# A change to a kernel

A Trainium2 kernel in Tile for eight cores. Each change is traced through the code before it is run; then its result is given, and at the end why.

## The reference

~~~python
import math
import jax, jax.numpy as jnp
from jax import lax
import numpy as np
D_MODEL = 1024
BATCH = 1
SEQ = 1024
DEPTH = 1
DEC_BATCH = 1
DEC_SEQ = 1024
PAST_LEN = 128
MIX_W = D_MODEL
POOL_W = MIX_W // 2
N_POOL = 4
POOL_GROUP = POOL_W // N_POOL
POOL_WINDOWS = (2, 4, 8, 16)
HEAD_DIM = 64
N_HEADS = (MIX_W - POOL_W) // HEAD_DIM
N_KV = 2
GROUP = N_HEADS // N_KV
Q_W = N_HEADS * HEAD_DIM
KV_W = N_KV * HEAD_DIM
IN_W = POOL_W + Q_W + 2 * KV_W
AX_DIM = HEAD_DIM // 2
ROPE_THETA = 10000.0
GRID_W = 64
Q_BLOCK = 128
D_FF = ((8 * D_MODEL // 3 + 255) // 256) * 256
PLE_DIM = 256
EPS = 1e-6
kernel_name = "hybrid_pool_gqa_axial_encoder"
def rms_norm(x, g):
    xf = x.astype(jnp.float32)
    y = xf * lax.rsqrt(jnp.mean(xf * xf, axis=-1, keepdims=True) + EPS)
    return (y * g.astype(jnp.float32)).astype(x.dtype)
def axial_rope_tables(seq):
    rows = seq // GRID_W
    row = jnp.repeat(jnp.arange(rows, dtype=jnp.float32), GRID_W)
    col = jnp.tile(jnp.arange(GRID_W, dtype=jnp.float32), rows)
    inv = 1.0 / (ROPE_THETA ** (jnp.arange(0, AX_DIM, 2, dtype=jnp.float32) / AX_DIM))
    ang = jnp.concatenate([row[:, None] * inv, col[:, None] * inv], axis=-1)
    return jnp.cos(ang), jnp.sin(ang)
def apply_rope(x, cos, sin):
    xf = x.astype(jnp.float32).reshape(*x.shape[:-1], HEAD_DIM // 2, 2)
    x0, x1 = xf[..., 0], xf[..., 1]
    c = cos[None, :, None, :]
    s = sin[None, :, None, :]
    out = jnp.stack([x0 * c - x1 * s, x0 * s + x1 * c], axis=-1)
    return out.reshape(x.shape).astype(x.dtype)
def pool_mixer(u, pool_w, pool_scale):
    B, S, _ = u.shape
    uf = u.astype(jnp.float32).reshape(B, S, N_POOL, POOL_GROUP)
    cs = jnp.concatenate([jnp.zeros((B, 1, N_POOL, POOL_GROUP), jnp.float32),
                          jnp.cumsum(uf, axis=1)], axis=1)
    t = jnp.arange(S)
    outs = []
    for g, w in enumerate(POOL_WINDOWS):
        lo = jnp.clip(t - w // 2, 0, S - 1)
        hi = jnp.clip(t + (w - 1 - w // 2), 0, S - 1)
        win = cs[:, hi + 1, g] - cs[:, lo, g]
        cnt = (hi - lo + 1).astype(jnp.float32)[None, :, None]
        outs.append(win / cnt - uf[:, :, g])
    m = jnp.stack(outs, axis=2).astype(u.dtype)
    y = jnp.einsum('bsgc,gcd->bsgd', m, pool_w)
    return y.reshape(B, S, POOL_W) * pool_scale
def block_attention(q, k, v):
    B, S, _, _ = q.shape
    nblk = S // Q_BLOCK
    scale = 1.0 / math.sqrt(HEAD_DIM)
    qb = q.reshape(B, nblk, Q_BLOCK, N_KV, GROUP, HEAD_DIM).transpose(1, 0, 2, 3, 4, 5)
    def one_block(qblk):
        s = jnp.einsum('bqkgd,bskd->bkgqs', qblk, k, preferred_element_type=jnp.float32) * scale
        p = jax.nn.softmax(s, axis=-1).astype(v.dtype)
        return jnp.einsum('bkgqs,bskd->bqkgd', p, v)
    o = lax.map(one_block, qb)
    return o.transpose(1, 0, 2, 3, 4, 5).reshape(B, S, Q_W)
def encoder_layer(x, p, ln_mix_pre, ln_mix_post, w_in, pool_w, pool_scale, q_norm, k_norm, w_out,
                  ln_ffn_pre, ln_ffn_post, w_gate, w_up, w_down, w_ple_proj, w_ple_gate, b_ple_gate):
    B, S, _ = x.shape
    cos, sin = axial_rope_tables(S)
    h = rms_norm(x, ln_mix_pre)
    z = h @ w_in
    u = z[..., :POOL_W]
    q = z[..., POOL_W:POOL_W + Q_W].reshape(B, S, N_HEADS, HEAD_DIM)
    k = z[..., POOL_W + Q_W:POOL_W + Q_W + KV_W].reshape(B, S, N_KV, HEAD_DIM)
    v = z[..., POOL_W + Q_W + KV_W:].reshape(B, S, N_KV, HEAD_DIM)
    pool_out = pool_mixer(u, pool_w, pool_scale)
    q = apply_rope(rms_norm(q, q_norm), cos, sin)
    k = apply_rope(rms_norm(k, k_norm), cos, sin)
    attn_out = block_attention(q, k, v)
    mix = jnp.concatenate([pool_out, attn_out], axis=-1) @ w_out
    x = x + rms_norm(mix, ln_mix_post)
    h = rms_norm(x, ln_ffn_pre)
    f = (jax.nn.silu(h @ w_gate) * (h @ w_up)) @ w_down
    x = x + rms_norm(f, ln_ffn_post)
    e = p @ w_ple_proj
    g = jax.nn.sigmoid((x @ w_ple_gate + b_ple_gate).astype(jnp.float32)).astype(x.dtype)
    return x + e * g
def setup_float32(seed: int = 0) -> dict:
    key = jax.random.key(0)
    ks = jax.random.split(key, 24)
    f32 = jnp.float32
    def nrm(k, shape, scale):
        return jax.random.normal(k, shape, f32) * scale
    def gain(k, shape):
        return 1.0 + 0.05 * jax.random.normal(k, shape, f32)
    return {
        "x_prompt": nrm(ks[0], (BATCH, SEQ, D_MODEL), 1.0),
        "x_sample": nrm(ks[1], (DEC_BATCH, DEC_SEQ, D_MODEL), 1.0),
        "p_prompt": nrm(ks[2], (DEPTH, BATCH, SEQ, PLE_DIM), 1.0),
        "p_sample": nrm(ks[3], (DEPTH, DEC_BATCH, DEC_SEQ, PLE_DIM), 1.0),
        "ln_mix_pre": gain(ks[4], (DEPTH, D_MODEL)),
        "ln_mix_post": gain(ks[5], (DEPTH, D_MODEL)),
        "w_in": nrm(ks[6], (DEPTH, D_MODEL, IN_W), D_MODEL ** -0.5),
        "pool_w": nrm(ks[7], (DEPTH, N_POOL, POOL_GROUP, POOL_GROUP), POOL_GROUP ** -0.5),
        "pool_scale": gain(ks[8], (DEPTH, POOL_W)),
        "q_norm": gain(ks[9], (DEPTH, HEAD_DIM)),
        "k_norm": gain(ks[10], (DEPTH, HEAD_DIM)),
        "w_out": nrm(ks[11], (DEPTH, MIX_W, D_MODEL), MIX_W ** -0.5),
        "ln_ffn_pre": gain(ks[12], (DEPTH, D_MODEL)),
        "ln_ffn_post": gain(ks[13], (DEPTH, D_MODEL)),
        "w_gate": nrm(ks[14], (DEPTH, D_MODEL, D_FF), D_MODEL ** -0.5),
        "w_up": nrm(ks[15], (DEPTH, D_MODEL, D_FF), D_MODEL ** -0.5),
        "w_down": nrm(ks[16], (DEPTH, D_FF, D_MODEL), D_FF ** -0.5),
        "w_ple_proj": nrm(ks[17], (DEPTH, PLE_DIM, D_MODEL), PLE_DIM ** -0.5),
        "w_ple_gate": nrm(ks[18], (DEPTH, D_MODEL, D_MODEL), D_MODEL ** -0.5),
        "b_ple_gate": nrm(ks[19], (DEPTH, D_MODEL), 0.02),
    }
def reference_float32(x_prompt, x_sample, p_prompt, p_sample, ln_mix_pre, ln_mix_post, w_in, pool_w, pool_scale,
              q_norm, k_norm, w_out, ln_ffn_pre, ln_ffn_post, w_gate, w_up, w_down,
              w_ple_proj, w_ple_gate, b_ple_gate):
    def trunk(x, p):
        for i in range(DEPTH):
            x = encoder_layer(x, p[i], ln_mix_pre[i], ln_mix_post[i], w_in[i], pool_w[i], pool_scale[i],
                              q_norm[i], k_norm[i], w_out[i], ln_ffn_pre[i], ln_ffn_post[i],
                              w_gate[i], w_up[i], w_down[i], w_ple_proj[i], w_ple_gate[i], b_ple_gate[i])
        return x
    y_prompt = trunk(x_prompt, p_prompt)
    y_sample = trunk(x_sample, p_sample)
    return (y_prompt, y_sample)
_drawn_inputs = setup_float32
def setup_float32(seed=0):
    import zlib
    import numpy as np
    out = dict(_drawn_inputs(seed))
    spreads = {}
    factors = {'q_norm': 8.0, 'k_norm': 8.0, 'b_ple_gate': 29.053}
    for name, (base, spread) in spreads.items():
        noise = np.random.default_rng([zlib.crc32(name.encode()), seed]).standard_normal(out[name].shape)
        drawn = base * np.exp(spread * noise) if base else spread * noise
        out[name] = __import__('jax').numpy.asarray(drawn.astype(out[name].dtype))
    for name, factor in factors.items():
        out[name] = (out[name] * factor).astype(out[name].dtype)
    return out
def setup_inputs():
    return {k: jnp.asarray(v).astype(jnp.bfloat16) for k, v in setup_float32(0).items()}
def reference(**inputs):
    out = reference_float32(**{k: v.astype(jnp.float32) for k, v in inputs.items()})
    return jax.tree.map(lambda v: v.astype(jnp.bfloat16), out)
~~~

## The kernel

This version passes the check below. Parts that the changes do not touch are left out, as marked.

~~~python
import contextlib
import types
import numpy as np
import concourse.bass as bass
import concourse.tile as tile
from concourse import mybir
from concourse.libnrt import PhysicalAddress, get_dma_mask_from_physical, logical_to_physical_core_id
from concourse.libnrt import TRN2_NUM_CORES_PER_NODE as NODE
BF = mybir.dt.bfloat16
F16 = mybir.dt.float16
F32 = mybir.dt.float32
ALU = mybir.AluOpType
ACT = mybir.ActivationFunctionType
AX = mybir.AxisListType
_SHARD = ("core_a", "core_b", "hbm")
EPS = 1e-6
WINDOWS = (2, 4, 8, 16)
MSCALE = 256.0
def input_shard_spec():
    return {
        "p_prompt": (None, None, _SHARD, None),
        "p_sample": (None, None, _SHARD, None),
    }
def _tables():
# ... lines 25 to 27 left out
    inv = (1.0 / (np.float32(10000.0) ** (np.arange(0, 32, 2, dtype=np.float32) / np.float32(32)))).astype(np.float32)
    ang = np.concatenate([row[:, None] * inv, col[:, None] * inv], axis=-1).astype(np.float32)
    c, s = np.cos(ang), np.sin(ang)
    rope = np.zeros((1024, 128), np.float32)
# ... lines 32 to 37 left out
    for g, w in enumerate(WINDOWS):
        lo = np.clip(t - w // 2, 0, 1023)
        hi = np.clip(t + (w - 1 - w // 2), 0, 1023)
        cnt[:, g, :] = (1.0 / (hi - lo + 1)).reshape(8, 128)
    mask = np.ones((8, 32), np.float32)
    mask[0, 0:8] = 0
    mask[0, 16:24] = 0
# ... lines 45 to 47 left out
def _route(logical, node_id_4):
    phys = [logical_to_physical_core_id(lg, node_id_4, trn_type="TRN2") for lg in (logical, logical - logical % 8)]
    return phys[1], get_dma_mask_from_physical(*phys)
def routes(arm):
    lg, node = arm.logical % NODE, arm.node_id_4
    first = lg - lg % 8
    total = sum(bin(_route(first + r, node)[1]).count("1") for r in range(1, 8))
    return (*_route(lg, node), total)
SAME_ARMS = [_route(lg, 0) for lg in range(NODE)] == [_route(lg, 1) for lg in range(NODE)]
def kernel(tc, ins, outs):
# ... lines 58 to 63 left out
    id16_d = nc.inline_tensor(np.eye(128, dtype=np.float16), name="ident_tab")
    xs = [ins["x_prompt"], ins["x_sample"]]
    ps = [ins["p_prompt"], ins["p_sample"]]
    w_in, w_out = ins["w_in"][0], ins["w_out"][0]
    w_gate, w_up, w_down = ins["w_gate"][0], ins["w_up"][0], ins["w_down"][0]
    w_pg, w_pp = ins["w_ple_gate"][0], ins["w_ple_proj"][0]
    ET = mybir.EngineType
    with contextlib.ExitStack() as stack, (
        tc.sbuf_pool(name="wr", bufs=8)) as wr, (
        tc.sbuf_pool(name="cst", bufs=1)) as cst, (
        tc.sbuf_pool(name="act", bufs=1)) as act, (
        tc.sbuf_pool(name="tmp", bufs=2)) as tmp, (
        tc.psum_pool(name="ps", bufs=1)) as ps_pool, (
        tc.manual_schedule(engines={ET.PE, ET.SP, ET.Activation, ET.DVE, ET.Pool})):
        ph1 = stack.enter_context(contextlib.ExitStack())
        p1 = ph1.enter_context(tc.sbuf_pool(name="p1", bufs=1))
        def pbank(shape, dt=F32, tag="st", bufs=3):
            return ps_pool.tile(shape, dt, name="ps_" + tag, tag=tag, bufs=bufs)
        phS = stack.enter_context(contextlib.ExitStack())
        psS = phS.enter_context(tc.psum_pool(name="psS", bufs=1))
        def pbig(shape, dt=F32):
            return psS.tile(shape, dt, name="ps_s", tag="s", bufs=2)
        w_in_r = w_in.rearrange("(ko p) n -> p ko n", p=128)
        wkv = wr.tile([128, 4096], BF, name="wr", tag="wr")[:, 0:2048].rearrange("p (a n) -> p a n", n=256)
        nc.scalar.dma_start(out=wkv[:, 0:4, :], in_=w_in_r[:, 0:4, 1024:1280])
        id16 = cst.tile([128, 128], F16, name="id16")
        nc.gpsimd.dma_start(out=id16[:], in_=id16_d[:, :])
        g8 = cst.tile([8, 3, 128], BF, name="g8")
        nc.gpsimd.dma_start(out=g8[:, 0, :], in_=ins["ln_mix_pre"][0].rearrange("(a b) -> a b", a=8))
        pid = nc.partition_id()
        warm = cst.tile([128, 512], BF, name="warm")
        nc.vector.memset(warm[:], 0.0)
        bple = cst.tile([128, 1024], BF, name="bple")
        nc.gpsimd.memset(bple[:], 0.0)
        wps = pbig([128, 2, 512])
        for i in range(8):
            nc.tensor.matmul(wps[:, 0, :], lhsT=warm[:, 0:128], rhs=warm[:], start=True, stop=True)
        nc.scalar.preload_act_table(ACT.Exp)
        x_sb = act.tile([128, 2, 1024], BF, name="x_sb")
        for t in range(2):
            nc.sync.dma_start(out=x_sb[:, t, :], in_=xs[t][0, bass.ds(pid * 128, 128), :])
        nc.sync.dma_start(out=wkv[:, 4:8, :], in_=w_in_r[:, 4:8, 1024:1280])
        qkn = cst.tile([128, 2, 64], BF, name="qkn")
        nc.scalar.dma_start(out=qkn[:, 0, :], in_=ins["k_norm"][0].partition_broadcast(128))
        rope = cst.tile([128, 128], F32, name="rope")
        nc.scalar.dma_start(out=rope[:], in_=rope_d[bass.ds(pid * 128, 128), :])
        xh_sb = tmp.tile([128, 1024], BF, name="xh_sb", tag="h", bufs=2)[0:32, :]
# ... lines 111 to 113 left out
        for t in range(2):
            nc.gpsimd.dma_start(out=xh_sb[t * 16:t * 16 + 8, :], in_=xs[t][0, bass.ds(left, 8), :])
            nc.gpsimd.dma_start(out=xh_sb[t * 16 + 8:t * 16 + 16, :], in_=xs[t][0, bass.ds(right, 8), :])
        hmask = cst.tile([32, 1], F32, name="hmask")
        nc.gpsimd.dma_start(out=hmask[:], in_=mask_d[bass.ds(pid * 32, 32), :])
        def wtile(src, ncols, pool=None, bufs=None):
            pool = pool or wr
            t_ = pool.tile([128, 4096], BF, name="wr", tag="wr")
            v = t_[:, 0:src.shape[1] * ncols].rearrange("p (a n) -> p a n", n=ncols)
            d = nc.sync.dma_start(out=v, in_=src)
            return v, d
        kaug = p1.tile([65, 8, 2, 2, 128], F16, name="kaug")
        icnt = p1.tile([128, 4, 128], F16, name="icnt")
        nc.sync.dma_start(out=qkn[:, 1, :], in_=ins["q_norm"][0].partition_broadcast(128))
        wq = wr.tile([128, 4096], BF, name="wr", tag="wr").rearrange("p (a n) -> p a n", n=512)
        for q in range(4):
            nc.sync.dma_start(out=wq[:, 2 * q:2 * q + 2, :], in_=w_in_r[:, 2 * q:2 * q + 2, 512:1024])
        nc.sync.dma_start(out=kaug[64:65].rearrange("o r g t k -> o (r g t k)"), in_=ones_d[:, :])
        p_sb = p1.tile([128, 2, 256], BF, name="p_sb")
        nc.sync.dma_start(out=g8[:, 1, :], in_=ins["ln_ffn_pre"][0].rearrange("(a b) -> a b", a=8))
        nc.sync.dma_start(out=g8[0:4, 2, :], in_=ins["pool_scale"][0].rearrange("(a b) -> a b", a=4))
        wu, _ = wtile(w_in_r[:, :, 0:512], 512)
        ones = cst.tile([128, 128], F16, name="ones")
        nc.vector.memset(ones[:], 1.0)
        mhalf = cst.tile([128, 8], F32, name="mhalf")
        nc.vector.memset(mhalf[:], -0.5)
        vaug = p1.tile([128, 8, 2, 2, 65], BF, name="vaug")
        mine_v = p1.tile([128, 2, 2, 65], BF, name="mine_v")
        nc.vector.memset(mine_v[:, :, :, 64:65], 1.0)
        negid = cst.tile([128, 128], BF, name="negid")
        nc.vector.tensor_scalar(out=negid[:], in0=id16[:], scalar1=-1.0 / MSCALE, scalar2=None, op0=ALU.mult)
        idb = cst.tile([128, 128], BF, name="idb")
        nc.vector.tensor_copy(idb[:], id16[:])
        def vtile():
            return tmp.tile([128, 16], F32, name="var", tag="var", bufs=4)
        def sstile():
            return tmp.tile([128, 2], F32, name="ss", tag="ss", bufs=6)
        def square(src, acc, parts=128):
            junk = tmp.tile([128, 1024], BF, name="junk", tag="junk", bufs=1)[0:parts, 0:src.free_size()]
            nc.scalar.activation(junk, src, ACT.Square, accum_out=acc)
        def power(v, parts=128, n=1):
            r = tmp.tile([128, 8], F32, name="rstd", tag="rstd", bufs=6)[0:parts, 0:n]
            nc.gpsimd.tensor_tensor(out=r, in0=v, in1=mhalf[0:parts, 0:n], op=ALU.pow)
            return r
        def mean_eps(ss, eps):
            v = vtile()
            nc.vector.tensor_scalar(out=v[:, 0:1], in0=ss[:, 0:1], scalar1=1.0 / 1024, scalar2=eps, op0=ALU.mult, op1=ALU.add)
            nc.vector.scalar_tensor_tensor(out=v[:, 1:2], in0=ss[:, 1:2], scalar=1.0 / 1024, in1=v[:, 0:1], op0=ALU.mult, op1=ALU.add)
            return v[:, 1:2]
        hT = p1.tile([128, 8, 2, 144], F16, name="hT")
        gT = cst.tile([128, 3, 8], F32, name="gT")
        def gain_ps(i, n):
            pg8 = pbank([128, n], BF)
            nc.tensor.transpose(pg8[:], g8[0:n, i, :], idb[0:n, 0:n])
            return pg8
        def x_T(t):
            pt = [pbank([128, 4, 128], BF) for _ in range(2)]
            for k in range(8):
                nc.tensor.transpose(pt[k // 4][:, k % 4, :], x_sb[:, t, k * 128:(k + 1) * 128], idb[:])
            for hf in range(2):
                ks = slice(hf * 4, hf * 4 + 4)
                if hf and not t:
                    for k in range(4, 8):
                        nc.scalar.activation(hT[:, k, t, 8:136], pt[1][:, k - 4, :], ACT.Copy, scale=gT[:, 0, k:k + 1])
                else:
                    nc.vector.tensor_tensor(out=hT[:, ks, t, 8:136], in0=pt[hf][:], in1=gT[:, 0, ks].unsqueeze(2).to_broadcast([128, 4, 128]), op=ALU.mult)
        nc.vector.tensor_copy(gT[:, 0, :], gain_ps(0, 8)[:])
# ... lines 181 to 185 left out
        def table(i, sc):
            C = cst.tile([128, 64], F32, name=f"C{i}")
            S = cst.tile([128, 64], F32, name=f"S{i}")
            gn = qkn[:, i, :]
            nc.vector.scalar_tensor_tensor(out=C[:], in0=gn, scalar=sc, in1=rope[:, 0:64], op0=ALU.mult, op1=ALU.mult)
            gp = gn.rearrange("p (i two) -> p i two", two=2)
            Sv = S[:].rearrange("p (i two) -> p i two", two=2)
            rv = rope[:, 64:128].rearrange("p (i two) -> p i two", two=2)
            for a in range(2):
                nc.vector.scalar_tensor_tensor(out=Sv[:, :, a], in0=gp[:, :, 1 - a], scalar=sc, in1=rv[:, :, a], op0=ALU.mult, op1=ALU.mult)
            return C, S
        tab_k = table(0, 1.0)
        tab_q = table(1, 0.125)
        epsx = cst.tile([128, 2], F32, name="epsx")
        vx = vtile()[:, 0:2]
        nc.vector.tensor_scalar(out=vx, in0=ssx[:], scalar1=1.0 / 1024, scalar2=EPS, op0=ALU.mult, op1=ALU.add)
        nc.vector.tensor_scalar(out=epsx[:], in0=vx, scalar1=EPS, scalar2=None, op0=ALU.mult)
        rx = power(vx, n=2)
        scratch = []
        for _ in range(2):
            a = p1.tile([128, 4, 2, 144], F32, name="a", tag="a", bufs=2)
            flat = a[:].rearrange("p g t e -> p (g t e)")
            scratch += [flat[:, i * 256:(i + 1) * 256] for i in range(4)]
        def rtile(n):
            if n == 256 and scratch:
                return scratch.pop(0)
            return tmp.tile([128, 512], F32, name="t2k", tag="t2k", bufs=5)[:, 0:n]
        def rope_square(src, na, nb):
            n = na * nb
            sq = rtile(n * 64)
            nc.scalar.activation(sq[:, 0:n * 64].rearrange("p (a b d) -> p a b d", a=na, d=64), src, ACT.Square)
            return sq
        def rope_norm(src, sq, nb, tab, eps, out):
            V = nc.vector
            C, S = tab
# ... lines 221 to 223 left out
            ss = tmp.tile([128, 16], F32, name="ssh", tag="ssh", bufs=3)
# ... lines 225 to 227 left out
            def v4(t_):
                return t_.rearrange("p (a b d) -> p a b d", a=2, d=64)
            def h4(ap, a):
                return ap.rearrange("p a b (i two) -> p a b i two", two=2)[:, :, :, :, a]
            def bc(ap, shape):
                return ap.unsqueeze(1).unsqueeze(1).to_broadcast(shape)
            def red():
                V.tensor_reduce(out=ss[:, 0:n], in_=sq[:, 0:n * 64].rearrange("p (h d) -> p h d", d=64), axis=AX.X, op=ALU.add)
            def var():
                V.scalar_tensor_tensor(out=v.rearrange("p (a b) -> p a b", a=2), in0=ss[:, 0:n].rearrange("p (a b) -> p a b", a=2),
                                       scalar=1.0 / 64, in1=eps.unsqueeze(2).to_broadcast([128, 2, nb]), op0=ALU.mult, op1=ALU.add)
            def pw():
                st.y = power(v, n=n)
            def cos():
                V.tensor_tensor(out=v4(t1), in0=src, in1=bc(C[:], sh), op=ALU.mult)
            def sin(a):
                V.tensor_tensor(out=h4(v4(t2), a), in0=h4(src, 1 - a), in1=bc(S2[:, :, a], [128, 2, nb, 32]), op=ALU.mult)
            def add():
                V.tensor_tensor(out=t1, in0=t1, in1=t2, op=ALU.add)
            def fin():
                V.tensor_tensor(out=out, in0=v4(t1), in1=st.y.rearrange("p (a b) -> p a b", a=2).unsqueeze(3).to_broadcast(sh), op=ALU.mult)
            st.red, st.var, st.pw, st.cos, st.sin, st.add, st.fin = red, var, pw, cos, sin, add, fin
            return st
        GB = [list(range(8))]
        mine_k = p1.tile([128, 2, 128], F16, name="mine_k")
        mine_ka = p1.tile([64, 2, 2, 128], F16, name="mine_ka")
        every = p1.tile([128, 8, 2, 128], F16, name="every")
        ccs = contextlib.ExitStack()
        cc = ccs.enter_context(tc.collective(replica_groups=GB, shared_outs=[every[:], kaug[0:64], vaug[:]], sems=3))
# ... lines 257 to 260 left out
        kro = tmp.tile([128, 2, 2, 64], F16, name="kro", tag="kro", bufs=1)
# ... lines 262 to 264 left out
        qT = p1.tile([128, 2, 4, 128], F16, name="qT")
        qaug = p1.tile([65, 2, 2, 2, 2, 128], F16, name="qaug")
        pqs = [None, None]
        def q_half(h, ks):
            for k in ks:
                nc.tensor.matmul(pq0[h][:, 0, 0:256].rearrange("p (g c) -> p g c", g=2), lhsT=hT[:, k, 0, 8:136],
                                 rhs=wq[:, k, :].rearrange("p (g h c) -> p g h c", g=2, h=2)[:, :, h, :], start=(k == 0), stop=(k == 7))
        def q_proj(t, k0, k1):
            if k0 == 0:
                pqs[t] = pbank([128, 512])
            for k in range(k0, k1):
                nc.tensor.matmul(pqs[t][:], lhsT=hT[:, k, t, 8:136], rhs=wq[:, k, :], start=(k == 0), stop=(k == 7))
        def rope_norm_pool(src, sq):
            G = nc.gpsimd
            C, S = tab_q
            S2 = S[:].rearrange("p (i two) -> p i two", two=2)
            qro = tmp.tile([128, 4, 2, 64], F16, name="qro", tag="qro", bufs=2)
            t1 = tmp.tile([128, 512], F32, name="t1", tag="t2k", bufs=5)
            t2 = tmp.tile([128, 512], F32, name="t2", tag="t2k", bufs=5)
            def v3(t_):
                return t_[:].rearrange("p (h d) -> p h d", d=64)
            def h3(t_, a):
                return t_[:].rearrange("p (h i two) -> p h i two", two=2, i=32)[:, :, :, a]
# ... lines 288 to 292 left out
            ss = tmp.tile([128, 16], F32, name="ssh", tag="ssh", bufs=3)
# ... lines 294 to 299 left out
        def q_transpose(t, qro, j0, j1):
            pqt = pbank([128, j1 - j0, 128], F16)
            for j in range(j0, j1):
                nc.tensor.transpose(pqt[:, j - j0, :], qro[:, j, :, :].rearrange("p g d -> p (g d)"), id16[:])
            nc.scalar.copy(qT[:, t, j0:j1, :], pqt[:])
        def q_aug(t, eng):
            for g in range(2):
                eng(qaug[0:64, t, :, g, :, :], qT[g * 64:(g + 1) * 64, t, :, :].rearrange("p (h j) k -> p h j k", h=2))
# ... lines 308 to 313 left out
        qro0 = tmp.tile([128, 4, 2, 64], F16, name="qro", tag="qro", bufs=2)
# ... lines 315 to 342 left out
        def halo_T(ks):
            for k in ks:
                nc.scalar.activation(hT[:, k, :, :].rearrange("p t (s e) -> p t s e", e=8)[:, :, ::17, :], ph[:, k, :].rearrange("p (t s e) -> p t s e", t=2, s=2), ACT.Copy, scale=gT[:, 0, k:k + 1])
        halo_T(range(1))
        q_proj(1, 0, 2)
        pk = pbank([128, 2, 128], F16, tag="o", bufs=1)
        for t in range(2):
            nc.tensor.transpose(pk[:, t, :], kro[:, t, :, :].rearrange("p g d -> p (g d)"), id16[:])
        pka = pbank([128, 2, 2, 128], F16)
        for g in range(2):
            for t in range(2):
                nc.tensor.transpose(pka[0:64, g, t, :], kro[:, t, g, :], id16[:])
        nc.scalar.copy(mine_k[:], pk[:])
        nc.scalar.copy(mine_ka[:], pka[0:64])
        vh = vtile()[0:32, 0:1]
        nc.vector.tensor_scalar(out=vh, in0=ssh, scalar1=1.0 / 1024, scalar2=EPS, op0=ALU.mult, op1=ALU.add)
        ue = p1.tile([128, 4, 288], F32, name="ue")
        rb = p1.tile([128, 2, 144], F32, name="rb")
        inc = cc.remote_dma_broadcast_einops(every[:].rearrange("p r t k -> p r (t k)"), mine_k[:].rearrange("p t k -> p (t k)"), remote_sem=cc.sems[0], repeat="R p f -> S p R f")
        inc = cc.remote_dma_broadcast_einops(kaug[0:64].rearrange("p r g t k -> p r (g t k)"), mine_ka[:].rearrange("p g t k -> p (g t k)"), remote_sem=cc.sems[1], repeat="R p f -> S p R f")
        inc = cc.remote_dma_broadcast_einops(vaug[:].rearrange("p r t g d -> p r (t g d)"), mine_v[:].rearrange("p t g d -> p (t g d)"), remote_sem=cc.sems[2], repeat="R p f -> S p R f")
        trigger = cc.last_trigger
        q_proj(1, 2, 8)
        halo_T(range(1, 8))
# ... lines 367 to 370 left out
        rq[1].sin(1)
        rq[1].add()
        rq[1].fin()
        rh = power(vh, 32)
        rhm = tmp.tile([32, 1], F32, name="rhm", tag="rhm", bufs=1)
        dg = p1.tile([128, 3, 128], F16, name="dg")
        q_transpose(0, qro0, 0, 2)
        qs1 = tmp.tile([128, 512], F32, name="qs1", tag="t2k", bufs=5)
        nc.scalar.copy(qs1[:], pqs[1][:])
        qsq1 = rope_square(pqs[1][:].rearrange("p (a h d) -> p a h d", a=1, d=64), 1, 8)
        for t in range(2):
            nc.scalar.activation(dg[:, t, :], id16[:], ACT.Copy, scale=rx[:, t:t + 1])
        nc.vector.tensor_tensor(out=rhm[:], in0=rh, in1=hmask[:], op=ALU.mult)
        q1_rest = rope_norm_pool(qs1, qsq1)
        q1 = next(q1_rest)
        pT = act.tile([128, 2, 2, 128], BF, name="pT")
        nc.scalar.activation(dg[0:32, 2, 0:32], id16[0:32, 0:32], ACT.Copy, scale=rhm[:])
        def u_proj(g):
            pu = pbank([128, 288])
            for k in range(8):
                nc.tensor.matmul(pu[:], lhsT=wu[:, k, g * 128:(g + 1) * 128], rhs=hT[:, k, :, :].rearrange("p t e -> p (t e)"), start=(k == 0), stop=(k == 7))
                if k == 3:
                    yield
            nc.scalar.copy(ue[:, g, :], pu[:])
            yield
        def u_scale(g):
            nc.gpsimd.tensor_tensor(out=ue[:, g, :], in0=ue[:, g, :], in1=rb[:].rearrange("p t e -> p (t e)"), op=ALU.mult)
        fl0 = u_proj(0)
        next(fl0)
        fl1 = u_proj(1)
        cc.wait_inc(cc.sems[0], inc, acquire=[every[:]])
        cc.wait_inc(cc.sems[1], inc, acquire=[kaug[0:64]])
        cc.wait_inc(cc.sems[2], inc, acquire=[vaug[:]])
        ccs.close()
        poolw = p1.tile([128, 4, 128], BF, name="poolw")
        first = nc.sync.dma_start(out=poolw[:], in_=ins["pool_w"][0].rearrange("g c d -> c g d"))
        tc.add_manual_dep(first.ins, trigger.ins.name, mybir.DependencyInfo(mybir.DependencyClass.Sync, mybir.DependencyReason.DATA), reason="the exchange goes first")
        nc.sync.dma_start(out=icnt[:].rearrange("p a b -> p (a b)"), in_=cnt_d[bass.ds(pid, 1), :].flatten().partition_broadcast(128))
        for t in range(2):
            nc.sync.dma_start(out=p_sb[:, t, :], in_=ps[t][0, 0])
        w_out_r = w_out.rearrange("(ko p) n -> p ko n", p=128)
        wo = [wtile(w_out_r[:, 4 * i:4 * i + 4, :], 1024)[0] for i in range(2)]
        gains = {}
        wpp = act.tile([128, 2, 1024], BF, name="wpp")
        nc.sync.dma_start(out=wpp[:], in_=w_pp.rearrange("(ko p) n -> p ko n", p=128))
        gains["ln_mix_post"] = cst.tile([128, 1024], BF, name="ln_mix_post")
        nc.sync.dma_start(out=gains["ln_mix_post"][:], in_=ins["ln_mix_post"][0].partition_broadcast(128))
        nc.sync.dma_start(out=bple[0:1, :], in_=ins["b_ple_gate"][0:1, :])
        wg_r = w_gate.rearrange("(ko p) n -> p ko n", p=128)
        wu_r = w_up.rearrange("(ko p) n -> p ko n", p=128)
        wgt, wut = [], []
        def load_gu(i, pg=None, pu=None):
            n = min(512, 2816 - 512 * i)
            wgt.append(wtile(wg_r[:, :, 512 * i:512 * i + n], n, pg)[0])
            wut.append(wtile(wu_r[:, :, 512 * i:512 * i + n], n, pu)[0])
        for i in range(3):
            load_gu(i)
        mixT = act.tile([128, 8, 2, 128], BF, name="mixT")
        mT = p1.tile([128, 4, 2, 128], BF, name="mT")
        def mixer():
            uev = ue[:].rearrange("p g (t e) -> p g t e", t=2)
            prev = uev
            for g in range(4):
# ... lines 434 to 436 left out
                a = p1.tile([128, 4, 2, 144], F32, name="a", tag="a", bufs=2)
                src = prev if g == 0 else prev[:, 1:5 - g]
                if g == 0:
                    i0, i1 = src[:, :, :, lo - 1:hi - 1], src[:, :, :, lo:hi]
                else:
                    i0, i1 = src[:, :, :, lo - sh:hi - sh], src[:, :, :, lo + sh:hi + sh]
                for t in range(2):
                    nc.gpsimd.tensor_tensor(out=a[:, 0:4 - g, t, lo:hi], in0=i0[:, :, t], in1=i1[:, :, t], op=ALU.add)
                md = tmp.tile([128, 2, 128], F32, name="md", tag="md", bufs=2)
                nc.gpsimd.tensor_tensor(out=md[:], in0=a[:, 0, :, 8:136], in1=icnt[:, g:g + 1, :].to_broadcast([128, 2, 128]), op=ALU.mult)
                nc.gpsimd.tensor_tensor(out=mT[:, g, :, :], in0=md[:], in1=uev[:, g, :, 8:136], op=ALU.subtract)
                prev = a
                if g == 0:
                    q_aug(1, nc.gpsimd.tensor_copy)
        def pool_out(g):
            py = pbank([128, 2, 128])
            nc.tensor.matmul(py[:], lhsT=poolw[:, g, :], rhs=mT[:, g, :, :], start=True, stop=True)
            nc.vector.tensor_scalar(out=mixT[:, g, :, :], in0=py[:], scalar1=gT[:, 2, g:g + 1], scalar2=None, op0=ALU.mult)
        def p_T():
            ppt = pbank([128, 2, 2, 128], BF)
            for t in range(2):
                for k in range(2):
                    nc.tensor.transpose(ppt[:, t, k, :], p_sb[:, t, k * 128:(k + 1) * 128], idb[:])
            nc.scalar.mul(pT[:], ppt[:], 0.5)
        e_sb = act.tile([128, 1024], BF, name="e_sb")
        def e_proj(t, hf, pe):
            for k in range(2):
                nc.tensor.matmul(pe[:], lhsT=pT[:, t, k, :], rhs=wpp[:, k, hf * 512:(hf + 1) * 512], start=(k == 0), stop=(k == 1))
        def e_first(hf):
            pe = pbank([128, 512])
            e_proj(0, hf, pe)
            nc.scalar.copy(e_sb[:, hf * 512:(hf + 1) * 512], pe[:])
        pmaxs = [tmp.tile([128, 2, 2, 2], F32, name=f"pmax{n}", tag="pmax", bufs=4) for n in range(4)]
        def s_unit(n, j2, c):
            t, h = n // 2, n % 2
            sp = pbig([128, 2, 512])
            for g in range(2):
                nc.tensor.matmul(sp[:, g, :], lhsT=qT[g * 64:(g + 1) * 64, t, 2 * h + j2, :],
                                 rhs=every[g * 64:(g + 1) * 64, 4 * c:4 * c + 4, t, :], start=True, stop=True)
            nc.vector.tensor_reduce(out=pmaxs[n][:, c, :, j2], in_=sp[:], axis=AX.X, op=ALU.max)
        negms = [None] * 4
        def neg_max(n):
            negms[n] = tmp.tile([128, 4], BF, name="negm", tag="negm", bufs=2)
            nc.vector.tensor_tensor(out=negms[n][:].rearrange("p (g j) -> p g j", g=2), in0=pmaxs[n][:, 0], in1=pmaxs[n][:, 1], op=ALU.max)
        def m_row(n):
            t, h = n // 2, n % 2
            pm = pbank([128, 512])
            for i in range(4):
                nc.tensor.matmul(pm[64:65, i * 128:(i + 1) * 128], lhsT=negms[n][:, i:i + 1], rhs=negid[:], start=True, stop=True)
            nc.scalar.copy(qaug[64:65, t, h].rearrange("p g j k -> p (g j k)"), pm[64:65, :])
        attns = [tmp.tile([128, 2, 4, 64], BF, name=f"attn{t}", tag="attn", bufs=2) for t in range(2)]
        LAG = 3
        def attn_steps(n):
            t, h = n // 2, n % 2
            po = pbank([128, 4, 65], tag="o", bufs=1)
            pend = []
            def pv(kb, PT):
                for i in range(4):
                    nc.tensor.matmul(po[:, i, :], lhsT=PT[:, i, :], rhs=vaug[:, kb, t, i // 2, :], start=(kb == 0 and i == 0), stop=(kb == 7 and i == 3), skip_group_check=True)
            for kb in range(8):
# ... lines 497 to 499 left out
                PT = p1.tile([128, 4, 128], BF, name="PT", tag="PT", bufs=6)
# ... lines 501 to 507 left out
            rs = tmp.tile([128, 4], F32, name="rs", tag="rs", bufs=2)
# ... lines 509 to 511 left out
        def attn_T(n):
            t, h = n // 2, n % 2
            pa = pbank([128, 2, 128], BF)
            for g in range(2):
                nc.tensor.transpose(pa[:, g, :], attns[t][:, g, 2 * h:2 * h + 2, :].rearrange("p j d -> p (j d)"), idb[:])
            for g in range(2):
                (nc.scalar.copy if n in (0, 3) else nc.vector.tensor_copy)(mixT[:, 4 + 2 * g + h, t, :], pa[:, g, :])
        def chain():
            for n in range(4):
                yield from attn_steps(n)
        units = [(n, j2, c) for n in range(4) for j2 in range(2) for c in range(2)]
        def fills():
            yield from fl1
            for g in range(2, 4):
                yield from u_proj(g)
            q_transpose(1, q1, 0, 4)
            yield
        def after_first():
            next(fl0)
            q_transpose(0, qro0, 2, 4)
            q_aug(0, nc.scalar.copy)
        def rb_row():
            prb = pbank([128, 288], tag="o", bufs=1)
            for t in range(2):
                nc.tensor.matmul(prb[:, t * 128:(t + 1) * 128], lhsT=ones[:], rhs=dg[:, t, :], start=True, stop=True)
            nc.tensor.matmul(prb[:, 256:288], lhsT=ones[0:32, :], rhs=dg[0:32, 2, 0:32], start=True, stop=True)
            nc.scalar.copy(rb[:, :, 8:136], prb[:, 0:256].rearrange("p (t e) -> p t e", t=2))
            prh = prb[:, 256:288].rearrange("p (t s e) -> p t s e", t=2, s=2)
            for s in range(2):
                nc.scalar.copy(rb[:, :, s * 136:s * 136 + 8], prh[:, :, s, :])
# ... lines 542 to 571 left out
        def pwide(n=2):
            return [psW.tile([128, 512], F32, name="ps_w", tag="w") for _ in range(n)]
        x1 = act.tile([128, 2, 1024], F32, name="x1")
        h2T = act.tile([128, 8, 2, 128], F16, name="h2T")
        KO = ((4, 6, 5, 7, 0, 1, 2, 3), (0, 1, 2, 3, 4, 6, 5, 7))
        def half_stats(src, st, hf, gain, eps):
            square(src[:], st.ss[:, hf:hf + 1])
            if hf:
                st.r = power(mean_eps(st.ss, eps))
            nc.vector.tensor_tensor(out=st.sg[:, hf * 512:hf * 512 + 512], in0=src[:], in1=gain[:, hf * 512:hf * 512 + 512], op=ALU.mult)
        def post_norm(st, base, out):
            for hf in range(2):
                sl = slice(hf * 512, hf * 512 + 512)
                nc.vector.scalar_tensor_tensor(out=out[:, sl], in0=st.sg[:, sl], scalar=st.r, in1=base[:, sl], op0=ALU.mult, op1=ALU.add)
        def stats(n=2):
            return types.SimpleNamespace(ss=sstile(), sg=tmp.tile([128, 1024], F32, name="sgn", tag="n", bufs=1), pm=pwide(n))
# ... lines 588 to 603 left out
        def mid_norm(t):
# ... lines 605 to 612 left out
            hs[t] = tmp.tile([128, 1024], F16, name="h", tag="h", bufs=2)
# ... lines 614 to 617 left out
        def h2_T(t):
            pt = [pbank([128, 4, 128], F16) for _ in range(2)]
            for k in range(8):
                nc.tensor.transpose(pt[k // 4][:, k % 4, :], hs[t][:, k * 128:(k + 1) * 128], id16[:])
            nc.vector.tensor_tensor(out=h2T[:, 0:4, t, :], in0=pt[0][:], in1=gT[:, 1, 0:4].unsqueeze(2).to_broadcast([128, 4, 128]), op=ALU.mult)
            for k in range(4, 8):
                nc.scalar.activation(h2T[:, k, t, :], pt[1][:, k - 4, :], ACT.Copy, scale=gT[:, 1, k:k + 1])
        aT = act.tile([128, 22, 2, 128], BF, name="aT")
        def ffn(b, t0, nt):
            pg = psW.tile([128, 2, 256], F32, name="ps_w", tag="w") if b % 2 else pbank([128, 2, 256])
            i, o = b // 4, (b % 4) * 128
            n = nt * 128
            for a, w in enumerate((wgt, wut)):
                for k in range(8):
                    nc.tensor.matmul(pg[:, a, 0:n], lhsT=w[i][:, k, o:o + 128], rhs=h2T[:, k, t0:t0 + nt, :].rearrange("p t e -> p (t e)"), start=(k == 0), stop=(k == 7))
            th = tmp.tile([128, 256], F32, name="th", tag="th", bufs=3)
            nc.scalar.activation(th[:, 0:n], pg[:, 0, 0:n], ACT.Tanh, scale=0.5)
            sg = tmp.tile([128, 256], F32, name="sg", tag="sg", bufs=3)
            nc.vector.scalar_tensor_tensor(out=sg[:, 0:n], in0=th[:, 0:n], scalar=1.0, in1=pg[:, 0, 0:n], op0=ALU.add, op1=ALU.mult)
            nc.vector.tensor_tensor(out=aT[:, b, t0:t0 + nt, :].rearrange("p t e -> p (t e)"), in0=pg[:, 1, 0:n], in1=sg[:, 0:n], op=ALU.mult)
        def steps(it, n):
            for _ in range(n):
                next(it, None)
# ... lines 641 to 651 left out
        for i in range(3):
            next(at)
            steps(w1, 1)
        next(at)
        p_T()
        next(m0)
        steps(w1, 3)
        for _ in at:
            pass
        next(m0)
        steps(w1, 3)
        attn_T(3)
        next(m0)
        next(m0)
        steps(w1, 3)
        e_first(0)
# ... lines 668 to 670 left out
        for b in range(early):
# ... lines 672 to 674 left out
            if b < 4:
                next(m1)
            if b == 5:
                e_first(1)
# ... lines 679 to 690 left out
        gains["ln_ffn_post"] = p2.tile([128, 1024], BF, name="ln_ffn_post")
        nc.sync.dma_start(out=gains["ln_ffn_post"][:], in_=ins["ln_ffn_post"][0].partition_broadcast(128))
        wpg_r = w_pg.rearrange("(ko p) n -> p ko n", p=128)
        wpg = [wtile(wpg_r[:, 4 * i:4 * i + 4, :], 1024)[0] for i in range(2)]
        for b in range(b0):
            ffn(b, 1, 1)
        for b in range(b0, 22):
            ffn(b, 0, 2)
        x2 = p2.tile([128, 2, 1024], F32, name="x2")
        x2T = p2.tile([128, 8, 2, 128], BF, name="x2T")
        gath = [wgt[3], wut[3], wgt[4], wut[4]]
        xbs = [None, None]
        def down_half(t, hf, pd, at=None, then=None):
            for k in range(22):
                if k == at:
                    then()
                nc.tensor.matmul(pd[hf][:], lhsT=aT[:, k, t, :], rhs=wd[k // 4][:, k % 4, hf * 512:(hf + 1) * 512], start=(k == 0), stop=(k == 21))
        def down_rows(t, st):
            xbs[t] = tmp.tile([128, 1024], BF, name="xb", tag="h", bufs=2)
            for a, b in ((0, 512), (512, 1024)):
                nc.vector.scalar_tensor_tensor(out=xbs[t][:, a:b], in0=st.sg[:, a:b], scalar=st.r, in1=x1[:, t, a:b], op0=ALU.mult, op1=ALU.add)
        def x2_T(t, pt, evac):
            for hf in range(2):
                for k in range(4 * hf, 4 * hf + 4):
                    nc.tensor.transpose(pt[hf][:, k % 4, :], xbs[t][:, k * 128:(k + 1) * 128], idb[:])
                evac[hf](x2T[:, hf * 4:hf * 4 + 4, t, :], pt[hf][:])
                yield
        def x2_rows(t, st, a, n, eng=nc.vector):
            sl = slice(a, a + n)
            if eng is nc.vector:
                eng.scalar_tensor_tensor(out=x2[:, t, sl], in0=st.sg[:, sl], scalar=st.r, in1=x1[:, t, sl], op0=ALU.mult, op1=ALU.add)
            else:
                eng.tensor_scalar(out=x2[:, t, sl], in0=st.sg[:, sl], scalar1=st.r, scalar2=None, op0=ALU.mult)
                eng.tensor_tensor(out=x2[:, t, sl], in0=x2[:, t, sl], in1=x1[:, t, sl], op=ALU.add)
        def t_banks():
            return [pbank([128, 4, 128], BF) for _ in range(2)]
        pieces = [(0, 0, 512), (0, 512, 256), (0, 768, 256)] + [(1, 256 * i, 256) for i in range(4)]
        gv = [gath[t * 2 + c // 512][:, :, c % 512:c % 512 + n] for t, c, n in pieces]
        def ple_bias(i, tag="st", bufs=3):
            t, c, n = pieces[i]
            pgt = pbank([128, 512], tag=tag, bufs=bufs)[:, 0:n]
            nc.tensor.matmul(pgt, lhsT=ones[:], rhs=bple[:, c:c + n], start=True, stop=False, skip_group_check=True)
            return pgt
        def ple_mm(i, pgt):
            t, c, n = pieces[i]
            for k in range(8):
                nc.tensor.matmul(pgt, lhsT=x2T[:, k, t, :], rhs=wpg[k // 4][:, k % 4, c:c + n], start=False, stop=(k == 7), skip_group_check=True)
            return pgt
        ys = [None] * len(pieces)
        def ple_gate(i, pgt, eng=nc.vector):
            t, c, n = pieces[i]
            sl = slice(c, c + n)
            sg = tmp.tile([128, 512], F32, name="sgm", tag="t2k", bufs=5)[:, 0:n]
            nc.scalar.activation(sg, pgt, ACT.Tanh, scale=0.5)
            yield
            m = tmp.tile([128, 512], F32, name="eg", tag="t2k", bufs=5)[:, 0:n]
            e = e1[c // 512][:, c % 512:c % 512 + n] if t else e_sb[:, sl]
            if eng is nc.gpsimd:
                eng.tensor_tensor(out=m, in0=sg, in1=e, op=ALU.mult)
            else:
                eng.scalar_tensor_tensor(out=m, in0=sg, scalar=1.0, in1=e, op0=ALU.add, op1=ALU.mult)
            yield
            ys[i] = tmp.tile([128, n], BF, name="y", tag=f"y{n}", bufs=6 if n == 256 else 1)[:]
            eng.tensor_tensor(out=ys[i], in0=m, in1=x2[:, t, sl], op=ALU.add)
        NP = len(pieces)
        AFTER = {0: (0,), 2: (1,), 3: (2,), 4: (3,), 6: (4, 5, 6)}
        def own(i):
            t, c, n = pieces[i]
            nc.scalar.dma_start(out=outs[t][0, 0:128, c:c + n], in_=ys[i])
        def send(cc, i):
            for arm in tc.SwitchCoreId([ET.Pool, ET.SP], n=NODE if SAME_ARMS else 2 * NODE):
                dst, mine, total = routes(arm)
                pa = PhysicalAddress.from_phys(dst)
                r = arm.logical % 8
                if r:
                    cc.remote_dma(gv[i][:, r, :], ys[i], remote_sem=cc.sems[i], local_sem=cc.sems[NP], pid=pa.pnc, routing_id=pa.rid, dma_engine_mask=mine)
                    if i == NP - 1:
                        cc.wait_inc(cc.sems[NP], NP * bin(mine).count("1"), acquire_for_writing=ys, block_collective=True)
                else:
                    if i == 0:
                        cc.wait_entry_barrier(synchronizes=[gt[:] for gt in gath])
                    for j in AFTER.get(i, ()):
                        t, c, n = pieces[j]
                        cc.wait_inc(cc.sems[j], total, acquire=[gv[j][:, 1:8, :]])
                        nc.sync.dma_start(out=outs[t][0, 128:1024, c:c + n].rearrange("(r p) f -> p r f", p=128), in_=gv[j][:, 1:8, :])
        def half(t, hf, st, at=None, then=None):
            down_half(t, hf, st.pm, at, then)
            half_stats(st.pm[hf], st, hf, gains["ln_ffn_post"], 4 * EPS)
        def last_quarters(st):
            t, v = 1, vtile()
            ss = sstile()
            for q in range(2):
                sl = slice(512 + 256 * q, 768 + 256 * q)
                pq = psW.tile([128, 512], F32, name="ps_w", tag="w")[:, 0:256]
                for k in range(22):
                    nc.tensor.matmul(pq, lhsT=aT[:, k, t, :], rhs=wd[k // 4][:, k % 4, sl], start=(k == 0), stop=(k == 21))
                square(pq, ss[:, q:q + 1])
                if q == 0:
                    nc.vector.tensor_scalar(out=v[:, 0:1], in0=st.ss[:, 0:1], scalar1=1.0 / 1024, scalar2=4 * EPS, op0=ALU.mult, op1=ALU.add)
                nc.vector.scalar_tensor_tensor(out=v[:, q + 1:q + 2], in0=ss[:, q:q + 1], scalar=1.0 / 1024, in1=v[:, q:q + 1], op0=ALU.mult, op1=ALU.add)
                if q:
                    st.r = power(v[:, 2:3])
                nc.vector.tensor_tensor(out=st.sg[:, sl], in0=pq, in1=gains["ln_ffn_post"][:, sl], op=ALU.mult)
        st = stats()
        half(0, 0, st)
        half(0, 1, st)
        down_rows(0, st)
        for a in (0, 512):
            x2_rows(0, st, a, 512)
        with tc.collective(replica_groups=GB, shared_outs=[gt[:] for gt in gath], sems=NP + 1) as cc:
            st = stats(1)
            pt = t_banks()
            p0 = ple_bias(0)
            copies = (nc.scalar.copy, nc.vector.tensor_copy)
            half(1, 0, st, 17, lambda: list(x2_T(0, pt, copies)))
            for _ in ple_gate(0, ple_mm(0, p0)):
                pass
            send(cc, 0)
            own(0)
            nc.gpsimd.tensor_tensor(out=x2[:, 0, 512:1024], in0=x2[:, 0, 512:1024], in1=e_sb[:, 512:1024], op=ALU.add)
            last_quarters(st)
            g1 = ple_gate(1, ple_mm(1, ple_bias(1)), nc.gpsimd)
            next(g1)
            g2 = ple_gate(2, ple_mm(2, ple_bias(2)), nc.gpsimd)
            next(g2)
            e1 = pwide()
            down_rows(1, st)
            x2_rows(1, st, 0, 256)
            pt = t_banks()
            xT = x2_T(1, pt, copies)
            next(xT)
            e_proj(1, 0, e1[0])
            next(xT)
            pn = ple_bias(3, "o", 1)
            for q in range(1, 4):
                x2_rows(1, st, 256 * q, 256)
            for i, g in ((1, g1), (2, g2)):
                for _ in g:
                    pass
                send(cc, i)
            for i in range(3, NP):
                ple_mm(i, pn)
                if i == 3:
                    e_proj(1, 1, e1[1])
                g = ple_gate(i, pn)
                next(g)
                if i == 3:
                    own(1)
                    own(2)
                else:
                    own(i - 1)
                pn = ple_bias(i + 1) if i + 1 < NP else None
                for _ in g:
                    pass
                send(cc, i)
            own(NP - 1)
        stack.close()
~~~

## The check

Each version is built for the chip and then run in the instruction-level simulator with its race detector on. The run must end, and the outputs must be finite and agree with the reference within bounds. A version can fail by a data race, a semaphore race, a deadlock, NaN or inf, wrong values, a read of memory that it has not written, or a refusal by the build. The simulator fills memory that was never written with NaN and refuses most reads of bytes that still belong to an earlier tile. Tile gives a tile its slot at its first write; tiles of one tag take their slots in the order in which the code first writes them, while other ready work may be reordered; a deadlock over slots is found when the kernel is built.

## Change 1, to the kernel above

~~~diff
--- before.py
+++ after.py
@@ -94,7 +94,6 @@
         warm = cst.tile([128, 512], BF, name="warm")
         nc.vector.memset(warm[:], 0.0)
         bple = cst.tile([128, 1024], BF, name="bple")
-        nc.gpsimd.memset(bple[:], 0.0)
         wps = pbig([128, 2, 512])
         for i in range(8):
             nc.tensor.matmul(wps[:, 0, :], lhsT=warm[:, 0:128], rhs=warm[:], start=True, stop=True)
@@ -415,7 +414,7 @@
         nc.sync.dma_start(out=wpp[:], in_=w_pp.rearrange("(ko p) n -> p ko n", p=128))
         gains["ln_mix_post"] = cst.tile([128, 1024], BF, name="ln_mix_post")
         nc.sync.dma_start(out=gains["ln_mix_post"][:], in_=ins["ln_mix_post"][0].partition_broadcast(128))
-        nc.sync.dma_start(out=bple[0:1, :], in_=ins["b_ple_gate"][0:1, :])
+        nc.sync.dma_start(out=bple[:], in_=ins["b_ple_gate"][0].partition_broadcast(128))
         wg_r = w_gate.rearrange("(ko p) n -> p ko n", p=128)
         wu_r = w_up.rearrange("(ko p) n -> p ko n", p=128)
         wgt, wut = [], []
@@ -729,7 +728,7 @@
         def ple_bias(i, tag="st", bufs=3):
             t, c, n = pieces[i]
             pgt = pbank([128, 512], tag=tag, bufs=bufs)[:, 0:n]
-            nc.tensor.matmul(pgt, lhsT=ones[:], rhs=bple[:, c:c + n], start=True, stop=False, skip_group_check=True)
+            nc.scalar.copy(pgt, bple[:, c:c + n])
             return pgt
         def ple_mm(i, pgt):
             t, c, n = pieces[i]
@@ -807,11 +806,13 @@
                 pass
             send(cc, 0)
             own(0)
+            p1_, p2_ = ple_bias(1), ple_bias(2)
+            pn = ple_bias(3, "o", 1)
             nc.gpsimd.tensor_tensor(out=x2[:, 0, 512:1024], in0=x2[:, 0, 512:1024], in1=e_sb[:, 512:1024], op=ALU.add)
             last_quarters(st)
-            g1 = ple_gate(1, ple_mm(1, ple_bias(1)), nc.gpsimd)
+            g1 = ple_gate(1, ple_mm(1, p1_), nc.gpsimd)
             next(g1)
-            g2 = ple_gate(2, ple_mm(2, ple_bias(2)), nc.gpsimd)
+            g2 = ple_gate(2, ple_mm(2, p2_), nc.gpsimd)
             next(g2)
             e1 = pwide()
             down_rows(1, st)
@@ -821,7 +822,6 @@
             next(xT)
             e_proj(1, 0, e1[0])
             next(xT)
-            pn = ple_bias(3, "o", 1)
             for q in range(1, 4):
                 x2_rows(1, st, 256 * q, 256)
             for i, g in ((1, g1), (2, g2)):
@@ -829,6 +829,7 @@
                     pass
                 send(cc, i)
             for i in range(3, NP):
+                ahead = ple_bias(i + 1) if i + 1 < NP else None
                 ple_mm(i, pn)
                 if i == 3:
                     e_proj(1, 1, e1[1])
@@ -839,7 +840,7 @@
                     own(2)
                 else:
                     own(i - 1)
-                pn = ple_bias(i + 1) if i + 1 < NP else None
+                pn = ahead
                 for _ in g:
                     pass
                 send(cc, i)
~~~

### Trace

1. Hunks in order.
 - Hunk 1 drops `nc.gpsimd.memset(bple[:], 0.0)`; buffer `bple` [128, 1024] BF in `cst`.
 - Hunk 2 loads `bple[:]` with the bias broadcast over 128 partitions, on the SP queue, instead of row 0 only.
 - Hunk 3 turns the bias matmul (`start=True`) of `ple_bias` into `nc.scalar.copy(pgt, bple[:, c:c + n])`, a ScalarE write into a PSUM bank of tag "st" (3 slots) or "o" (1 slot).
 - Hunk 4 calls `ple_bias(1)`, `ple_bias(2)` and `ple_bias(3, "o", 1)` before `last_quarters`, and uses `p1_`, `p2_` later.
 - Hunk 5 removes the later `pn = ple_bias(3, "o", 1)`.
 - Hunks 6 and 7 take bias i+1 before `ple_mm(i, pn)`, under the name `ahead`, and hand it to `pn`.

2. Hunks 1 and 2: are all bytes of `bple` written before a read? `ins["b_ple_gate"]` is (1, 1024), so `[0]` is a 1024-vector and the broadcast gives [128, 1024], as with `ln_mix_post`. Source and destination are both bf16, so the SP queue performs no cast. All 128 rows are filled by one DMA, and the reader is a tracked ScalarE copy much later. Nobody needs the zeros any more, since the ones-matmul that summed the rows is gone. Closed by `out=bple[:]`.

3. Hunk 3, legality: ScalarE may write PSUM with a 4-byte dtype, and `pbank` defaults to F32. The input is bf16 in SBUF. The widest piece is 512 fp32 values, exactly one bank. This is legal.

4. Hunk 3, accumulation: does the copied bias survive `ple_mm`? The lines there are `start=False, stop=(k == 7)` for every k from 0 to 7. No matmul of the group has `start=True` now. The Trainium skill's PSUM page says that ScalarE writes neither set nor clear the written-bits, that a matmul without the first flag adds where the bit is set and overwrites where it is clear, and that the only safe seed is 0. So each piece depends on what the previous TensorE user of its bank left. The history must be followed bank by bank.

5. Bank of p0 (piece 0, columns 0..511). "st" users just before are the even-numbered calls of `ffn`: `pg = psW.tile(...) if b % 2 else pbank([128, 2, 256])`. The last block loop ends at b = 21, so the last "st" user is b = 20. After it the `half(0, ...)` calls use `st.pm`, which are `psW` banks. In the collective, `pt = t_banks()` takes two "st" slots and p0 the third. With the slots rotating in order, call them A, B, C: pt takes A and B, and p0 takes C, last used by `ffn(20, 0, 2)`; whichever slot it gets, its last user is an even `ffn` tile.

6. Bits that `ffn` leaves in C, with n = 256. For a = 0, k = 0 the start flag clears the bank, then columns 0..255 are set through k = 7. For a = 1, k = 0 the start flag clears the whole bank's bits again, columns 0..255 included, and sets 256..511. No later a = 0 matmul follows. The state left is: columns 0..255 clear, columns 256..511 set, in all four quadrants. The data of a = 0 is untouched by that clear, which is why `ffn` itself is right.

7. Now piece 0 under that state. The copy puts b[0..511] into C. `ple_mm(0, p0)` at k = 0: columns 0..255 have clear bits, so the product replaces the bias; columns 256..511 add to it. For k = 1..7 everything accumulates. Result: the pre-activation of columns 0..255 lacks `b_ple_gate`, while columns 256..511 have it. The old line `start=True, stop=False` set the bits for the whole piece; that line is gone. This is a fault.

8. Pieces 1 and 2. `p1_` and `p2_` take A and B, whose last users were the bf16 transposes of `x2_T(0, pt, copies)`. The same page says that a 2-byte transpose clears the bank's bits as the first flag does, and that in the chip tests a bf16 transpose did not set the bits of its own outputs. By that statement the whole bias of 256 columns is overwritten in each of the two pieces. Should a model set bits on transposes instead, the fault of step 7 still stands, because it rests on plain matmuls.

9. Piece 3 in "o". The printed earlier user is `po` [128, 4, 65]: start only at kb = 0, i = 0, then the four groups set columns 0..259. Columns 0..255 are then set, so this piece would add its bias correctly, unless an omitted line used "o" later. Pieces 4, 5 and 6: `t_banks()` for x2_T(1) takes C and A; ahead 4 takes B, last used by `p2_` whose matmuls set columns 0..255, so it adds. Ahead 5 takes C and ahead 6 takes A, both after bf16 transposes, so by step 8 they lose the bias.

10. Could the moved allocations block? The "st" order is pt A, B; p0 C; p1_ A; p2_ B; pt C, A; ahead 4 B; ahead 5 C; ahead 6 A. p1_ needs the first evacuation of `x2_T(0)`, run inside `half(1, 0, ...)`, earlier. The second pt needs p0's tanh (finished through `for _ in ple_gate(0, ...)`) and p1_'s tanh, run by the first `next(g1)`. Ahead 4 needs `next(g2)`, ahead 5 and 6 need `xT` drained by both `next(xT)` calls. Every release precedes its taker in each queue. In "o", po's readers belong to the attention, long finished. No cycle appears. `e1` uses `psW`, untouched.

11. Is the ScalarE write against the PE ordered? Each pair shares a tile, so Tile orders the copy before `ple_mm(i)` and the tanh after it. While ScalarE fills `ahead`, the PE works in another tile, hence another bank. With i = 6, `ahead` is None and is not used afterwards. No race or never-written read: all columns of `pgt` are written by the copy and then by matmuls, so values are finite. `_tables` and other omitted lines do not decide this.

12. Is the loss large enough? The bias is 0.02 times 29.053, a standard deviation near 0.58. Dropping it shifts the sigmoid argument by about 0.58 for a quarter of the first tile's columns at least. A gate near 0.5 moves by about 0.14, multiplied by e of order 1, far beyond bf16 rounding.

13. Ranking: the lost bias of piece 0's columns 0..255 is certain on any schedule, since the clear by `ffn`'s second start precedes it in program order; the transposed banks add to it. Nothing stops the run or makes NaN, so the forecast is finite, wrong outputs.

Verdict before the run: it gives wrong values (chance of passing: 4 in 100).

### Result

The version gave wrong values.

~~~text
AssertionError: relative error 4.784431e-02 > 2e-2
assert 0.047844314861643596 < 0.02
~~~

## Trying a fix

Steps 4, 7 and 8 found it: relative error 4.784431e-02, over the bound 2e-2, is `bple` lost wherever `ple_mm` meets clear written-bits. The seed must set its bits; an identity matmul does, keeping the broadcast load and early biases, whereas `ones` would multiply by 128.

~~~diff
--- before.py
+++ after.py
@@ -729,5 +729,5 @@
             t, c, n = pieces[i]
             pgt = pbank([128, 512], tag=tag, bufs=bufs)[:, 0:n]
-            nc.scalar.copy(pgt, bple[:, c:c + n])
+            nc.tensor.matmul(pgt, lhsT=idb[:], rhs=bple[:, c:c + n], start=True, stop=False, skip_group_check=True)
             return pgt
         def ple_mm(i, pgt):
~~~

`start=True` makes the first write overwrite and set the bits of every column of the piece, so all eight products add to exactly one bias. The new risk is the early PE writes: p1_, p2_ and `ahead` now wait on slots inside the PE queue. Each release stands earlier in program order, and open groups lie in separate banks, so no deadlock or lost sum is expected. SBUF and PSUM totals stay the same. Chance of passing: 93 in 100.

The patched version passed the check.

The run confirms that an identity matmul with `start=True` restores every piece's bias; the patched version was not run on a chip. It cures the fault, keeping the broadcast load, the dropped memset and the early biases, none tested alone. It gives up the ScalarE write and puts the bias back on TensorE. "The seed must set its bits" is too strong: with `start=True` on the first product of `ple_mm`, VectorE could also add `bple` after the last one. No other printed accumulation starts from a ScalarE write.

## Why change 1 failed

The deciding rule is from the Trainium skill's PSUM page: ScalarE writes neither set nor clear the written-bits, and a matmul without the first flag adds where the bit is set and overwrites where it is clear. In the kernel before the change, `lhsT=ones[:]` with `start=True` protected these lines by setting the bits. By the same page a chip would be harmed by the failing version, without an error.

The trace in hindsight. Steps 4, 6 and 7 decided it, and the cause is right.

Step 5 is false: "pt takes A and B, and p0 takes C". `ple_bias(0)` writes `p0` before `x2_T` writes `pt`, so with slots rotating `p0` takes A and `pt` B and C. Its fallback, any even `ffn` tile, saves the finding.

Piece 2 of step 8 follows a transpose.

The releases in step 10 come before their takers, so no deadlock follows; the patched version, with the biases written by TensorE, ran to its end.

Step 9's "The printed earlier user is `po`" omits `pk` and `prb`, both "o".

Step 6's n = 256 rests on the left-out `b0`. With n = 128 the second start would leave columns 0..255 clear all the same, so the lost bias does not turn on it.

To carry over. When a PSUM accumulation's starting matmul is replaced by a ScalarE or VectorE write, check which written-bits the bank's previous TensorE user left. Only a seed of zero is right on trn2 whatever they are. Take slots in order of first write, not of the `tile()` call.
